# A change to a kernel

A Trainium2 kernel in Tile. Each change is traced through the code before it is run; then its result is given, and at the end why.

## The inputs

From the reference program:

~~~python
D_MODEL = 1024
BATCH = 1
SEQ = 1024
DEPTH = 1
DEC_BATCH = 1
DEC_SEQ = 64
PAST_LEN = 128
CHUNK = 64
PLE_DIM = 256
W_A = D_MODEL
N_BLOCKS_A = 16
BLOCK_A = W_A // N_BLOCKS_A
CONV_W = 4
LRU_C = 8.0
N_HEADS_B = 16
HEAD_DIM = 64
W_B = N_HEADS_B * HEAD_DIM
Q_BLOCK = 128
N_BRANCH = 2
D_IN_TOTAL = 2 * W_A + 4 * W_B + N_HEADS_B + N_BRANCH * D_MODEL
EPS = 1e-6
kernel_name = "hawk_fox_parallel_stream_step"
_drawn_inputs = setup_inputs
def setup_inputs(seed: int = 0) -> dict:
    key = jax.random.key(seed)
    ks = jax.random.split(key, 32)
    f32 = jnp.float32
    nrm = lambda k, shape, s=1.0: (jax.random.normal(k, shape, f32) * s)
    u_a = jax.random.uniform(ks[20], (DEPTH, W_A), f32, minval=0.9, maxval=0.999)
    a0 = u_a ** (1.0 / LRU_C)
    return {
        "x_prompt": nrm(ks[0], (BATCH, SEQ, D_MODEL)),
        "x_sample": nrm(ks[1], (DEC_BATCH, DEC_SEQ, D_MODEL)),
        "p_prompt": nrm(ks[2], (DEPTH, BATCH, SEQ, PLE_DIM)),
        "p_sample": nrm(ks[3], (DEPTH, DEC_BATCH, DEC_SEQ, PLE_DIM)),
        "cache_k": nrm(ks[4], (DEPTH, DEC_BATCH, PAST_LEN, N_HEADS_B, HEAD_DIM)),
        "cache_v": nrm(ks[5], (DEPTH, DEC_BATCH, PAST_LEN, N_HEADS_B, HEAD_DIM)),
        "cache_logf": jax.nn.log_sigmoid(3.0 + nrm(ks[6], (DEPTH, DEC_BATCH, PAST_LEN, N_HEADS_B))),
        "state_h": nrm(ks[7], (DEPTH, DEC_BATCH, W_A), 0.5),
        "state_conv": nrm(ks[8], (DEPTH, DEC_BATCH, CONV_W - 1, W_A)),
        "w_in": nrm(ks[9], (DEPTH, D_MODEL, D_IN_TOTAL), D_MODEL ** -0.5),
        "conv_w": nrm(ks[10], (DEPTH, CONV_W, W_A), 0.5),
        "conv_b": nrm(ks[11], (DEPTH, W_A), 0.01),
        "w_rg_a": nrm(ks[12], (DEPTH, N_BLOCKS_A, BLOCK_A, BLOCK_A), BLOCK_A ** -0.5),
        "b_rg_a": nrm(ks[13], (DEPTH, W_A), 0.01),
        "w_rg_x": nrm(ks[14], (DEPTH, N_BLOCKS_A, BLOCK_A, BLOCK_A), BLOCK_A ** -0.5),
        "b_rg_x": nrm(ks[15], (DEPTH, W_A), 0.01),
        "a_param": jnp.log(a0) - jnp.log1p(-a0),
        "b_f": 3.0 + nrm(ks[16], (DEPTH, N_HEADS_B), 0.5),
        "w_branch": nrm(ks[17], (DEPTH, N_BRANCH, W_A, D_MODEL), W_A ** -0.5),
        "w_o": nrm(ks[18], (DEPTH, D_MODEL, D_MODEL), D_MODEL ** -0.5),
        "g_pre": 1.0 + nrm(ks[19], (DEPTH, D_MODEL), 0.01),
        "g_post": 1.0 + nrm(ks[21], (DEPTH, D_MODEL), 0.01),
        "w_ple_gate": nrm(ks[22], (DEPTH, D_MODEL, D_MODEL), D_MODEL ** -0.5),
        "w_ple_proj": nrm(ks[23], (DEPTH, PLE_DIM, D_MODEL), PLE_DIM ** -0.5),
        "g_ple": 1.0 + nrm(ks[24], (DEPTH, D_MODEL), 0.01),
    }
def setup_inputs(seed=0):
    import zlib
    import numpy as np
    out = dict(_drawn_inputs(seed))
    spreads = {}
    factors = {'cache_logf': 14.419,
     'b_rg_a': 46.096,
     'b_rg_x': 42.548,
     'g_pre': 5.664,
     'g_post': 42.057,
     'g_ple': 64.0,
     'state_conv': 2.946,
     'conv_b': 5.969}
    for name, (base, spread) in spreads.items():
        noise = np.random.default_rng([zlib.crc32(name.encode()), seed]).standard_normal(out[name].shape)
        drawn = base * np.exp(spread * noise) if base else spread * noise
        out[name] = __import__('jax').numpy.asarray(drawn.astype(out[name].dtype))
    for name, factor in factors.items():
        out[name] = (out[name] * factor).astype(out[name].dtype)
    return out
~~~

## The kernel

This version passes the check below. Parts that the changes do not touch are left out, as marked.

~~~python
import heapq
from collections import deque
import concourse.bass as bass
import concourse.tile as tile
from concourse import mybir
F32 = mybir.dt.float32
F32R = mybir.dt.float32r
AF = mybir.ActivationFunctionType
ALU = mybir.AluOpType
AX = mybir.AxisListType
P = 128
D = 1024
KT = D // P
SEQ = 1024
DEC = 64
T = SEQ + DEC
NBLK = SEQ // P
PAST = 128
NH = 16
# ... lines 20 to 26 left out
CH = [(0, 364), (364, 364), (728, 360)]
# ... lines 28 to 32 left out
W_SC = 1092
# ... lines 34 to 43 left out
class Pool:
    def __init__(self, tc, **kw):
        self.guard = tc.tile_pool(**kw)
        self.pool = self.guard.__enter__()
    def tile(self, *a, **kw):
        return self.pool.tile(*a, **kw)
    def close(self):
        self.guard.__exit__(None, None, None)
def hybrid_step(tc, a, o):
# ... lines 53 to 55 left out
    def sb(name, bufs=1, side=None):
        kw = {"side": side} if side else {}
        return Pool(tc, name=name, bufs=bufs, reuse_waits="tile", **kw)
    def ps(name, bufs=1):
# ... lines 60 to 64 left out
    def sub(eng, out, in0, in1):
        return eng.tensor_tensor(out=out, in0=in0, in1=in1, op=ALU.subtract)
# ... lines 67 to 92 left out
    pool.affine_select(out=ident[:, :], in_=ident[:, :], compare_op=ALU.is_equal, fill=0.0,
# ... lines 94 to 96 left out
    for j in range(2):
        m = mask_s[j * HD:(j + 1) * HD, PAST:]
        pool.affine_select(out=m, in_=m, compare_op=ALU.is_ge, fill=NEG,
# ... lines 100 to 122 left out
    def half_log1p_exp_neg_abs(pl, x, w, name):
        e, s, q = (pl.tile([P, w], F32, name=f"{name}_{k}")[:, :] for k in "esq")
# ... lines 125 to 139 left out
    def passes(out, pairs):
        for i, ((ah, al), (bh, bl)) in enumerate(pairs):
            three(out, ah, al, bh, bl, i == 0, i == len(pairs) - 1)
    def passes_half(out, pairs):
        n = len(pairs)
        for i, (xhl, (bh, bl)) in enumerate(pairs):
            if i == 0:
                pe.matmul(out, xhl, bh, start=True, stop=False)
            pe.matmul(out[:DEC, :], xhl[:, :DEC], bl, start=False, stop=False)
            if i > 0:
                pe.matmul(out, xhl, bh, start=False, stop=(i == n - 1))
    def panel_steps(pl, wh, wl, xs, evac, chunks=CH):
        for c, (t0, n) in enumerate(chunks):
            acc = pl.tile([P, 512], F32, name="acc", tag="acc")
            for k in range(KT):
                three(acc[:, :n], wh[:, k, :], wl[:, k, :], xs[k][0][:, t0:t0 + n], xs[k][1][:, t0:t0 + n],
                      k == 0, k == KT - 1)
                if k == KT - 1:
                    evac(c, t0, n, acc[:, :n])
                yield
    def run(steps):
        for _ in steps:
            pass
    def chunk(steps):
        for _ in range(KT):
            next(steps)
    w_in = a["w_in"]
    w_br = a["w_branch"]
    order = tc.manual_schedule(engines={pe.engine})
    order.__enter__()
    wpool = sb("wpool", bufs=2)
    w_raw = wpool.tile([P, 2 * KT * P], F32, name="w_raw", bufs=1)
    raw_pair = w_raw.rearrange("p (k n) -> p k n", k=KT)
    raw_half = [w_raw[:, i * KT * P:(i + 1) * KT * P] for i in range(2)]
    def panels(src):
        return [src[..., i * P:(i + 1) * P] for i in range(2)]
    def cols(c, n=2):
        return w_in[:, c:c + n * P]
    gates = deque((cols(c + k * P), (d[k], d[k + 1])) for c, d in ((C_MA, d_ma), (C_MB, d_mb), (C_GB, d_gb))
                  for k in range(0, KT, 2))
    quads = [([cols(c + p * P)], ((t, p), (t, p + 1))) for p in range(0, NP, 2) for c, t in ((C_K, "k"), (C_Q, "q"))]
    some = [(cols(C_XA, 1), d_x0)] + [(cols(C_GA + k * P, 1), d_ga[k]) for k in GA_EARLY]
    for (s1, d1), (s2, d2) in (some[:2], some[2:]):
        quads.append(([s1, s2], (("r", d1), ("r", d2))))
    for _ in range(MORE):
        src, (d1, d2) = gates.pop()
        quads.append(([src], (("r", d1), ("r", d2))))
    gates[7] = cols(C_MB + (KT - 2) * P, 1), (d_mb[KT - 2],)
    n_gates = len(gates)
    branch_a = []
    for k in range(KT):
        branch_a += [("x", k + 1)] if k + 1 < KT else []
        branch_a += [("g", k)] if k not in GA_EARLY else []
    branch_a.insert(-1, ("f", KT - 1))
    later = deque([(cols({"x": C_XA, "g": C_GA, "f": C_MB}[t] + k * P, 1), ((t, k),)) for t, k in branch_a]
                  + [(w_br[i * D:(i + 1) * D, k * P:(k + 2) * P], ((t, k), (t, k + 1)))
                     for i, t in enumerate("ab") for k in range(0, KT, 2)])
    held_back = [True]
    n_single = [0]
    ahead = deque()
    def load_panel(dst, src, pin=lambda inst: inst):
        n = KT // 4
        for i in range(4):
            pin(sp.dma_start(dst[:, i * n:(i + 1) * n, :], src[i * n * P:(i + 1) * n * P].rearrange(
                "(k p) n -> p k n", p=P)))
    def look_ahead():
        while len(ahead) < 2:
            if held_back[0] and len(gates) <= n_gates - PLAIN // 2:
                return
            if not (gates or later):
                return
            src, tags = (gates or later)[0]
            if any(not e[3] and max(len(tags), e[4]) > 1 for e in ahead):
                return
            (gates or later).popleft()
            if len(tags) > 1:
                dst = raw_pair
                raws_ = panels(raw_pair)
            else:
                dst = raw_half[n_single[0] % 2].rearrange("p (k n) -> p k n", k=KT)
                raws_ = [dst]
                n_single[0] += 1
# ... lines 222 to 232 stand in the diff
                pool.dma_start(wl[:, :, :], raw, accum_op=ALU.add)
# ... lines 234 to 247 stand in the diff
        s = s or wpool.tile([P, GC], F32, name="st")
        copy_act(s[:, :n], z)
        act.dma_start(dst[:, t0:t0 + n], s[:, :n])
    mm = ps("mm", bufs=2)
    xpool = sb("xpool")
    XH = [xpool.tile([P, 4, T], F32R, name=f"xh{g}") for g in range(2)]
    XL = [xpool.tile([P, 4, T], F32R, name=f"xl{g}") for g in range(2)]
    xs = [(XH[k // 4][:, k % 4, :], XL[k // 4][:, k % 4, :]) for k in range(KT)]
    p1t = ps("p1t", bufs=2)
    p1v = ps("p1v", bufs=4)
    p1 = sb("p1")
    flp = sb("flp", side="right")
    fl = flp.tile([P, NBLK + 1, NH], F32, name="fl")
    lp = flp.tile([P, NH], F32, name="lp")
    bf = p1.tile([P, NH], F32, name="bf")
    x_src = [(a["x_prompt"][b * P:(b + 1) * P, :], P, b * P) for b in range(NBLK)]
    x_src.append((a["x_sample"], DEC, SEQ))
    wvh = p1.tile([P, KT, 1040], F32R, name="wvh")
    wvl = p1.tile([P, KT, 1040], F32R, name="wvl")
    wf_raw = p1.tile([P, KT, NH], F32, name="wf_raw")
    xsl = p1.tile([P, KT, P], F32R, name="xsl")
    p1x = sb("p1x")
    g_pre = p1x.tile([P, D], F32, name="g_pre")
    x_in = []
    x_nm = {}
    def load_x(b):
        src, n, _ = x_src[b]
        t = p1x.tile([P, D], F32, name="x_in", tag="x_in", bufs=2)
        sp.dma_start(t[:n, :], src)
        x_in.append(t)
    raws = {}
    def load_wv(k):
        if k in (3, 4):
            raw = raw_half[k - 3]
        else:
            raw = p1x.tile([P, D], F32, name="wv_raw", tag="wv_raw", bufs=3)
        sp.dma_start(raw[:, :], w_in[k * P:(k + 1) * P, C_V:C_V + D])
        raws[k] = raw
    def split_wv(k):
        raw = raws.pop(k)
        copy_act(wvh[:, k, :D], raw[:, :])
        sub(dve, wvl[:, k, :D], raw[:, :], f(wvh[:, k, :D]))
    def square_x(b):
        _, n, t0 = x_src[b]
        x = x_in[b]
        xn = p1x.tile([P, D], F32, name="xn", tag="xn", bufs=1)
        ss = tiny(n, "ss")
        act.activation(out=xn[:n, :], in_=x[:n, :], func=AF.Square, accum_out=ss)
        x_nm[b] = xn, ss
    def rstd_x(b):
        r = tiny(x_src[b][1], "r_r")
        rstd_of(x_nm[b][1], r, 1.0 / D)
        x_nm[b] = x_nm[b][0], r
    def scale_x(b):
        _, n, _ = x_src[b]
        x = x_in[b]
        xn, r = x_nm[b]
        for c in (slice(0, D // 2), slice(D // 2, D)):
            dve.scalar_tensor_tensor(out=xn[:n, c], in0=x[:n, c], scalar=r, in1=g_pre[:n, c],
                                     op0=ALU.mult, op1=ALU.mult)
        x_nm[b] = xn
    def norm_x(b):
        square_x(b)
        rstd_x(b)
        scale_x(b)
    def turn_x(b):
        _, n, t0 = x_src[b]
        xn = x_nm.pop(b)
        for g in range(2):
            tp = p1t.tile([P, 4, P], F32, name="tp", tag="tp")
            for j in range(4):
                k = 4 * g + j
                pe.transpose(tp[:, j, :n], xn[:n, k * P:(k + 1) * P], ident[:n, :n])
            h, l = XH[g][:, :, t0:t0 + n], XL[g][:, :, t0:t0 + n]
            copy_act(h, tp[:, :, :n])
            sub(dve, l, tp[:, :, :n], f(h))
            if n == DEC:
                pool.tensor_copy(xsl[:, 4 * g:4 * g + 4, :DEC], f(h))
                pool.tensor_copy(xsl[:, 4 * g:4 * g + 4, DEC:], f(l))
    turned = {}
# ... lines 328 to 346 left out
    def turn_diag(b):
        x, dg = x_in[b], turned[b]
        turned[b] = [p1t.tile([P, 4, P], F32, name="tp", tag="tp") for _ in range(2)]
        for k in range(KT):
            pe.matmul(turned[b][k // 4][:, k % 4, :], x[:, k * P:(k + 1) * P], dg[:, :], start=True, stop=True)
    def x_hi(b, ks):
        for k in ks:
            copy_act(xs[k][0][:, b * P:(b + 1) * P], turned[b][k // 4][:, k % 4, :], scale=gT[:, k:k + 1])
    def x_lo(b, ks):
        for k in ks:
            h, l = (t[:, b * P:(b + 1) * P] for t in xs[k])
# ... lines 358 to 370 left out
    g_p = mm.tile([P, 512], F32, name="g_p", tag="acc")
# ... lines 372 to 378 left out
    pair = [[p1v.tile([P, 512], F32, name="vacc", tag="vacc") for _ in VCH]]
    pair.append([p1v.tile([P, 512], F32, name="vacc", tag="vacc"),
                 mm.tile([P, 512], F32, name="acc", tag="acc"), mm.tile([P, 512], F32, name="acc", tag="acc")])
    def rows(b, ks):
        for k in ks:
            xh, xl = (t[:, b * P:(b + 1) * P] for t in xs[k])
            for p in (0, 2, 1):
                for c, (_, w) in enumerate(VCH):
                    wh, wl = weights(k, c)
                    pe.matmul(pair[b][c][:, :w], xl if p == 2 else xh, wl if p == 1 else wh,
# ... lines 389 to 408 left out
    for ks in (range(2, 4), range(4, KT)):
        x_hi(0, ks)
        x_lo(0, ks)
# ... lines 412 to 423 left out
    at = 0
# ... lines 425 to 430 left out
    def evac_v(b, c, acc):
        _, n, t0 = x_src[b]
# ... lines 433 to 479 left out
    for b in range(2, NBLK + 1):
        _, n, t0 = x_src[b]
        for c, (_, w) in enumerate(VCH):
            acc = p1v.tile([P, 512], F32, name="vacc", tag="vacc")
            if b < NBLK:
                passes(acc[:, :w], [((xs[k][0][:, t0:t0 + P], xs[k][1][:, t0:t0 + P]), weights(k, c))
# ... lines 486 to 500 left out
        if b == 4:
# ... lines 502 to 508 left out
            for i, t in enumerate(blk(0, 1)):
                sp.dma_start(d_b12[i], f(t))
        elif b == 5:
# ... lines 512 to 515 left out
        if b == NBLK - 2:
            look_ahead()
            split_next(dve)
        elif b == NBLK - 1:
            plain_1 = panel()
# ... lines 521 to 526 left out
    def gate_panel(tag, w, room=lambda c: None):
        return panel_steps(mm, *w, xs, lambda c, t0, n, z: spill(tag[1], t0, n, z, room(c)))
# ... lines 529 to 534 left out
    def split_pair(i, raws_, got):
        a1, a2 = raws_
        a11, a12, a21, a22 = a1[:, :4, :], a1[:, 4:, :], a2[:, :4, :], a2[:, 4:, :]
        def split(pl, names, parts, bufs):
            n = 4 * len(names)
            sfx = "" if pl is wpool else str(n)
            wh = pl.tile([P, n, P], F32R, name="wh" + sfx, tag="wh" + sfx, bufs=bufs)
            wl = pl.tile([P, n, P], F32R, name="wl" + sfx, tag="wl" + sfx, bufs=bufs)
            for i_, x in enumerate(parts):
                ks_ = slice(4 * i_, 4 * i_ + x.shape[1])
                copy_act(wh[:, ks_, :], x)
                sub(dve, wl[:, ks_, :], x, f(wh[:, ks_, :]))
            for i_, name in enumerate(names):
                got[name] = wh[:, 4 * i_:4 * i_ + 4, :], wl[:, 4 * i_:4 * i_ + 4, :]
# ... lines 549 to 554 left out
        split(wpool, ("a11", "a12"), [a1[:, :, :]], 2)
        yield
        split(sp_, ("s2", "s3"), [s2, a21], 1)
        yield
        split(wpool, ("s1", "a22"), [s1, a22], 2)
        yield
        split(sp_, ("s4",), [s4], 1)
# ... lines 562 to 565 left out
    chunk(steps)
# ... lines 567 to 570 left out
    chunk(steps)
    split_half(ra, T2, 1)
    plain_2 = panel()
# ... lines 574 to 583 left out
    pairs.append(load_pair(1))
# ... lines 585 to 587 left out
    chunk(steps)
    next(first_split)
    chunk(steps)
# ... lines 591 to 598 left out
    def running_sums():
        tri = p1b.tile([P, P], F32, name="tri")
        pool.memset(tri[:, :], 1.0)
        pool.affine_select(out=tri[:, :], in_=tri[:, :], compare_op=ALU.is_ge, fill=0.0,
# ... lines 603 to 616 left out
        s_p = mm.tile([P, 512], F32, name="cum_p", tag="acc")
# ... lines 618 to 629 left out
        cs = p1b.tile([P, 2, NH], F32, name="cs")
        dve.tensor_copy(cs[:, 0, :], cs_p)
        dve.tensor_copy(cs[:DEC, 1, :], cs_p2[:DEC, :])
        yield
        yield
        for b in range(NBLK):
            ct = mm.tile([P, 512], F32, name="ct", tag="acc")[:NH, :P]
# ... lines 637 to 645 left out
        cs_t = mm.tile([P, 512], F32, name="cs_t", tag="acc")
        pe.transpose(cs_t[:NH, :PAST], cs[:, 0, :], ident[:, :])
        pe.transpose(cs_t[:NH, PAST:PAST + DEC], cs[:DEC, 1, :], ident[:DEC, :DEC])
# ... lines 649 to 677 left out
    def product(acc, a, b, first):
        (ah, al), (bh, bl) = a, b
        for k in range(4):
            for p, (l, r) in enumerate(((ah, bh), (ah, bl), (al, bh))):
                for c in range(2):
                    pe.matmul(acc[:, c, :CW], l[:, k, :], r[:, k, c * CW:(c + 1) * CW],
                              start=(first and k == 0 and p == 0), stop=(k == 3 and p == 2),
                              skip_group_check=not first)
    def keys_out(p, ss, c0, t0, blocks):
        cols = slice(p * P, (p + 2) * P)
        tp = mm.tile([P, 512], F32, name="tpk", tag="acc")
        c = c0
        for i, n in enumerate(blocks):
            for j, s in enumerate(ss):
                pe.transpose(tp[:n, (2 * i + j) * P:(2 * i + j + 1) * P], s[:, c:c + n], ident[:, :])
            c += n
        for i, n in enumerate(blocks):
            n_st[0] += 1
            st = (wpool.tile([P, GC], F32, name="st") if n_st[0] % 3 else
# ... lines 697 to 702 left out
    def put(kind, arg, z, in1, h):
# ... lines 704 to 722 left out
        if kind == "k":
            kept[arg, h] = s
            p = arg - arg % 2
            if (p, h) in kept and (p + 1, h) in kept:
                ss = [kept.pop((p + j, h)) for j in range(2)]
                c = 0
                for blocks in ((P, P), (P, P), (HT - 4 * P,)) if h == 0 else ((P, P), (P, SEQ - HT - 3 * P), (DEC,)):
                    owed.append((n_prod[0] + 1, lambda c=c, blocks=blocks: keys_out(p, ss, c, h * HT + c, blocks)))
                    c += sum(blocks)
    def seven(i, w, ahead_, last):
# ... lines 733 to 740 left out
        def part(name):
            return sp_.tile([P, 2, CW], F32, name=name, tag=name, bufs=1)[:, :, :]
# ... lines 743 to 747 left out
        p1 = part("p1_")
# ... lines 749 to 752 left out
        u2 = part("u2_")
        dve.tensor_tensor(out=u2, in0=zb, in1=p1, op=ALU.add)
        tcc, zc = bank()
        if last:
            mul(tcc, w["s1"], T1, True)
            for j, t in enumerate(blk(0, 1)):
# ... lines 759 to 763 left out
        u3 = part("u3_")
# ... lines 765 to 776 left out
    for i in range(len(quads)):
        nxt, w_nxt = None, {}
        last = i + 1 == len(quads)
        if not last:
            if i + 2 < len(quads):
                pairs.append(load_pair(i + 2))
# ... lines 783 to 791 left out
    first_fill = panel()
# ... lines 793 to 809 left out
    pool.affine_select(out=mask[:, SEQ - P:], in_=mask[:, SEQ - P:], compare_op=ALU.is_ge, fill=NEG,
                       base=0, pattern=[[-1, P]], channel_multiplier=1)
    LS = PAST + DEC
# ... lines 813 to 820 left out
    pool.affine_select(out=rows[:, :HD], in_=rows[:, :HD], compare_op=ALU.is_ge, fill=0.0,
                       base=3, pattern=[[0, HD]], channel_multiplier=-1)
    pool.affine_select(out=rows[:, HD:P], in_=rows[:, HD:P], compare_op=ALU.is_ge, fill=0.0,
# ... lines 824 to 837 left out
    def book(engine, at, ns, do=None):
# ... lines 839 to 868 left out
    def book_split():
        if ahead and ahead[0][2] is None:
            e = ahead[0]
            raw = e[1]
            wh = wpool.tile([P, KT, P], F32R, name="wh")
            wl = wpool.tile([P, KT, P], F32R, name="wl")
            e[2] = wh, wl
            def low():
                sub(dve, wl[:, :, :], raw, f(wh[:, :, :]))
                e[3] = True
                look_ahead()
            at = book("A", now[0] + 5000.0, A_W, lambda: copy_act(wh[:, :, :], raw))
            book("D", at, D_W, low)
    def filler():
        left = deque()
        nxt = first_fill
        while True:
# ... lines 886 to 890 left out
            (_, dst), w = nxt
            nxt = None
            book_split()
            def evac(c, t0, n, z, dst=dst):
# ... lines 895 to 897 left out
                left.append(book("A", now[0] + 497.0 + HOP_PE, A_ST, do))
            for _ in panel_steps(mm, *w, xs, evac):
# ... lines 900 to 920 left out
    def load_sample(p):
# ... lines 922 to 928 left out
        t["ks"] = [p2.tile([P, LS], F32R, name=f"ks{i}", tag=f"ks{i}", bufs=1) for i in "hl"]
        for i in range(2):
            sp.dma_start(f(t["ks"][i][:, PAST:]), d_k[i, p][:, SEQ:])
# ... lines 932 to 938 left out
        at = book("D", now[0] + HOP_PE, per(D_MAX, n), lambda: dve.tensor_tensor_reduce(
            out=s[:, :n], in0=s[:, :n], in1=m, scale=-1.0, scalar=-NEG, op0=ALU.add, op1=ALU.min, accum_out=nm))
        free = book("A", at, per(A_EXP, n), lambda: act.activation(
            out=pr[:, :n], in_=s[:, :n], func=AF.Exp, scale=-1.0, bias=nm, accum_out=sm))
        at = book("D", free, D_INV, lambda: dve.reciprocal(out=sm, in_=sm))
# ... lines 944 to 963 left out
    def turn(u, g, q2, pr):
# ... lines 965 to 975 left out
        for i, (kb, par) in enumerate(blocks):
# ... lines 977 to 981 left out
        at = book("A", now[0] + HOP_PE, per(A_HI, 512 - o0), high)
# ... lines 983 to 989 left out
    def values(u, g, h, q2):
# ... lines 991 to 996 left out
        for j in range(2):
# ... lines 998 to 1001 left out
            tc.declare_no_dep(pe.matmul(pv[:, :256], v, th[:, c], start=False, stop=(g == q2 and j == 1)).ins, high.ins,
                              reason="ordered through the low part")
# ... lines 1004 to 1008 left out
        def join():
            dve.tensor_tensor(out=y[:, :], in0=pv[:HD, :256], in1=lo[:, :], op=ALU.add)
            y_left.append((d_y[h // 2][(h % 2) * HD:(h % 2 + 1) * HD, q2 * 256:(q2 + 1) * 256], y))
            leave(1)
        at = book("A", now[0] + HOP_PE, A_LO, lambda: copy_act(lo[:, :], pv[HD:, :256]))
        v_free.popleft()
        v_free.append(book("D", at, D_Y, join))
    def sample_keys(p):
# ... lines 1017 to 1020 left out
        kh, kl = (x[:, :PAST] for x in t["ks"])
        at = book("A", now[0] + HOP_PE, per(A_HI, P), lambda: copy_act(kh, tp[:, :P]))
        return book("D", at, per(D_LO, P), lambda: sub(dve, kl, tp[:, :P], f(kh)))
    def sample_scores(p):
        t = smp[p]
        s = p2s.tile([P, 512], F32, name="s1", tag="s1")
        three(s[:, :LS], *(x[:, :] for x in qs + t["ks"]), True, False)
# ... lines 1028 to 1039 left out
        at = book("A", now[0] + HOP_PE, per(A_HI, P), lambda: copy_act(pt[:, 0, :], tp[:, :P]))
        return book("A", at - HOP, per(A_HI, P), lambda: copy_act(pt[:DEC, 1, :], tp[:DEC, P:2 * P]))
    def sample_values(p):
# ... lines 1043 to 1048 left out
        at = now[0] + HOP_PE
        for j in range(2):
            js = slice(j * HD, (j + 1) * HD)
            at = book("D", at, D_YS, lambda js=js: dve.tensor_copy(ys[js, :], pv[js, js]))
        book("D", at, 0.0, lambda: sp.dma_start(d_y[p][:, SEQ:], ys[:, :]))
        v_free.popleft()
        v_free.append(at)
# ... lines 1056 to 1059 left out
    for u, (h, q2) in enumerate(units):
        p = h // 2
        if u % UP == 0:
            t_q.append(("sk", p, 0))
# ... lines 1064 to 1067 left out
        if u % UP == 1:
            s_q.append(("ss", p, 0))
        if u % UP == 2:
            t_q.append(("st", p, 0))
            v_q.append(("sv", p, 0))
# ... lines 1073 to 1079 left out
    last_t = {u: ("t", u, q2) for u, (h, q2) in enumerate(units)}
# ... lines 1081 to 1102 left out
    def go(step):
        kind, x, i = step
        if kind == "s":
# ... lines 1106 to 1109 left out
            prs.setdefault(x, []).append(pr)
# ... lines 1111 to 1113 left out
            elif x % 4 == 3 and i == 1:
                load_head(h + 2)
        elif kind == "ss":
            s_free["s1"], due[step] = sample_scores(x)
        elif kind == "v":
# ... lines 1119 to 1122 left out
        elif kind == "sv":
# ... lines 1124 to 1126 left out
        else:
# ... lines 1128 to 1133 left out
            t_free.append(due[step])
# ... lines 1135 to 1141 left out
    fill = filler()
    while s_q or t_q or v_q:
        catch_up()
        times = [(i, ready(q[0])) for i, q in enumerate((s_q, t_q, v_q)) if q]
        times = [(i, at) for i, at in times if at is not None]
        best = next((i for i, at in times if at + SLACK <= now[0]), None)
        if best is None:
            if next(fill, False):
# ... lines 1150 to 1154 left out
    while next(fill, False):
# ... lines 1156 to 1163 left out
    mm.close()
    mm = ps("mm8", bufs=8)
    ypool = sb("ypool", side="right")
    ya = [tuple(ypool.tile([P, T], F32R, name=f"ya{i}{k}") for i in "hl") for k in range(5)]
    def shared(n, dt, name):
        return ypool.tile([P, T if n == "sg" else W_SC], dt, name=name, tag=f"{n}_e", bufs=1)
    lent = {n: shared(n, F32, f"{n}_e") for n in ("sg", "q", "u", "e", "x", "r")}
    p3 = sb("p3")
# ... lines 1172 to 1175 left out
    def room(name, k):
        if k in lent_k:
            return lent[name][:, :]
        return p3.tile([P, T if name == "sg" else W_SC], F32, name=name)[:, :]
    def recur_in(k):
        raw = wpool.tile([P, GC], F32, name="st")[:, :2 * P].rearrange("p (i n) -> p i n", i=2)
        gh = p3.tile([P, 2, P], F32R, name="g_h")
        gl = p3.tile([P, 2, P], F32R, name="g_l")
        pool.memset(raw[:, :, :], 0.0)
        for i, name in enumerate(("w_rg_a", "w_rg_x")):
# ... lines 1186 to 1188 left out
        xp = p3.tile([P, W_SC + 3], F32, name="xp")
        pool.memset(xp[:, 0:3], 0.0)
        pool.memset(xp[:, W_SC + 2:W_SC + 3], 0.0)
# ... lines 1192 to 1198 left out
        def evac(c, t0, n, z):
# ... lines 1200 to 1203 left out
        tag, w = panel()
        assert tag == ("x", k)
        return panel_steps(mm, *w, xs, evac)
    mixed = {}
    def convolve(k):
# ... lines 1209 to 1211 left out
        pool.tensor_copy(fin[:, 3:6, k], xp[:, W_SC - 1:W_SC + 2])
        u = room("u", k)
        dve.tensor_scalar(out=u, in0=xp[:, 0:W_SC], scalar1=cv(V_CW, k), scalar2=cv(V_CB, k),
                          op0=ALU.mult, op1=ALU.add)
        for tap in range(1, 4):
            dve.scalar_tensor_tensor(out=u, in0=xp[:, tap:tap + W_SC], scalar=cv(V_CW + tap * KT, k),
# ... lines 1218 to 1220 left out
    def split_u(k):
        u = us[k]
        uh = p3.tile([P, W_SC], F32R, name="uh")
        ul = p3.tile([P, W_SC], F32R, name="ul", tag="ul")
        copy_act(uh[:, :], u)
        sub(dve, ul[:, :], u, f(uh[:, :]))
        us[k] = u, uh, ul
    def gate(k):
        (u, uh, ul), (gh, gl) = us.pop(k), gws.pop(k)
        x, r = room("x", k), room("r", k)
        for i, dst, bias in ((1, x, V_BX), (0, r, V_BA)):
            for c in range(3):
                cs_ = slice(c * GC, (c + 1) * GC)
                acc = mm.tile([P, 512], F32, name="gacc", tag="acc")
                three(acc[:, :GC], gh[:, i, :], gl[:, i, :], uh[:, cs_], ul[:, cs_], True, True)
                act.activation(out=dst[:, cs_], in_=acc[:, :GC], func=AF.Sigmoid, bias=cv(bias, k))
        sig[k] = x, r
        mixed[k] = u
    def mix_u(k):
        x, u = sig[k][0], mixed.pop(k)
        dve.tensor_tensor(out=x, in0=x, in1=u, op=ALU.mult)
    def decay(k):
        x, r = sig[k]
        col = slice(k, k + 1)
        e = room("e", k)
        act.activation(out=e, in_=r, func=AF.Exp, scale=nsp8[:, col])
        act.activation(out=r, in_=r, func=AF.Tanh, scale=sp4[:, col])
        eq[k] = e
    def decay_a(k):
        e, t = eq[k], sig[k][1]
        q = room("q", k)
        dve.scalar_tensor_tensor(out=q, in0=e, scalar=1.0, in1=t, op0=ALU.add, op1=ALU.mult)
        dve.tensor_scalar(out=q, in0=q, scalar1=-1.0, scalar2=1.0, op0=ALU.mult, op1=ALU.add)
        dve.memset(q[:, SEQ:SEQ + 3], 0.0)
        eq[k] = e, q
    def set_sigmoid():
        act.activation(out=warm[:, :], in_=warm[:, :], func=AF.Sigmoid)
    def root(k):
        r = sig[k][1]
        act.activation(out=r, in_=r, func=AF.Sqrt)
    def state_in(k):
        (x, r), (e, q) = sig[k], eq[k]
        dve.scalar_tensor_tensor(out=r, in0=e, scalar=1.0, in1=r, op0=ALU.add, op1=ALU.mult)
        dve.tensor_tensor(out=x, in0=x, in1=r, op=ALU.mult)
        dve.tensor_copy(x[:, SEQ + 2:SEQ + 3], cv(V_H0, k))
    def scan(k):
        col = slice(k, k + 1)
        (x, r), (e, q) = sig.pop(k), eq.pop(k)
        dve.tensor_tensor_scan(out=e, data0=q, data1=x, initial=0.0, op0=ALU.mult, op1=ALU.add)
        pool.tensor_copy(fin[:, 6, col], e[:, SEQ - 1:SEQ])
        pool.tensor_copy(fin[:, 7, col], e[:, W_SC - 2:W_SC - 1])
        states[k] = r, e
    def state(k):
        state_in(k)
        scan(k)
    def output(k):
        sg, (r, e) = silus.pop(k), states.pop(k)
        if k == 5:
            y = p3.tile([P, W_SC + 3], F32, name="xp")[:, :W_SC]
        elif k == 7:
            y = room("r", 0)
        else:
            y = r if k in lent_k else sg
        outs[k] = y
        dve.tensor_tensor(out=y[:, :SEQ], in0=e[:, :SEQ], in1=sg[:, :SEQ], op=ALU.mult)
        dve.tensor_tensor(out=y[:, SEQ:T], in0=e[:, SEQ + 3:SEQ + 3 + DEC], in1=sg[:, SEQ:T], op=ALU.mult)
    def split_y(k):
        y = outs.pop(k)[:, :T]
        copy_act(ya[k][0][:, :T], y)
        sub(dve, ya[k][1][:, :T], y, f(ya[k][0][:, :T]))
    def own_gate(k):
        sg = silus[k] = room("sg", k)
        def evac(c, t0, n, z):
            c_ = slice(t0, t0 + n)
            act.activation(out=sg[:, c_], in_=z, func=AF.Sigmoid)
            dve.tensor_tensor(out=sg[:, c_], in0=z, in1=sg[:, c_], op=ALU.mult)
        if k in GA_EARLY:
            sp.dma_start(sg[:, :T], d_ga[k])
            return None
        tag, w = panel()
        assert tag == ("g", k)
        return panel_steps(mm, *w, xs, evac)
    def early_gate(k):
        sg = silus[k]
        s = room("q", 0)
# ... lines 1306 to 1318 stand in the diff
                if evac:
                    evac(c, t0, n, self.accs[c][:, :n])
    seq = tc.manual_schedule(engines={act.engine, dve.engine})
    seq.__enter__()
    recur_in(0)
    xa = recur_in(1)
    convolve(0)
    split_u(0)
    run(xa)
    for k in range(0, KT - 2, 2):
        for n in range(k, min(k + 2, 4)):
            copy_weights(n)
        ga = own_gate(k)
        if k == 0:
            chunk(ga)
        gate(k)
        convolve(k + 1)
        mix_u(k)
        if k:
            early_gate(k - 1)
        if k:
            split_y(k - 2)
            chunk(ga)
        split_u(k + 1)
        chunk(ga)
        if k:
            state(k - 1)
            output(k - 1)
        run(ga)
        own_gate(k + 1)
        xa = recur_in(k + 2)
        chunk(xa)
        chunk(xa)
        if k:
            split_y(k - 1)
        run(xa)
        gate(k + 1)
        convolve(k + 2)
        mix_u(k + 1)
        decay(k)
        xa = recur_in(k + 3)
        split_u(k + 2)
        decay_a(k)
        chunk(xa)
        decay(k + 1)
        decay_a(k + 1)
        chunk(xa)
        root(k)
        root(k + 1)
        set_sigmoid()
        state(k)
        output(k)
        run(xa)
    k = KT - 2
    ga = own_gate(k)
    gate(k)
    convolve(k + 1)
    mix_u(k)
    split_u(k + 1)
    split_y(k - 2)
    chunk(ga)
    chunk(ga)
    state(k - 1)
    run(ga)
# ... lines 1383 to 1391 stand in the diff
    decay(k)
    decay_a(k)
# ... lines 1394 to 1406 stand in the diff
    scan(k + 1)
    output(k + 1)
    ya.append((shared('x', F32R, 'yah6'), shared('q', F32R, 'yal6')))
    split_y(6)
    ya.append((shared('e', F32R, 'yah7'), shared('sg', F32R, 'yal7')))
# ... lines 1412 to 1422 stand in the diff
    yb = [tuple(ybpool.tile([P, T], F32R, name=f"yb{i}{k}") for i in "hl") for k in range(KT)]
    p4 = sb("p4", bufs=2)
    def branch_b(k):
        t = p4.tile([P, T], F32, name="yb_in")
        z = p4.tile([P, T], F32, name="gb_in")
        s = p4.tile([P, T], F32, name="gb_s", bufs=1)
        sp.dma_start(t[:, :], d_y[k])
        sp.dma_start(z[:, :], d_gb[k])
        act.activation(out=s[:, :], in_=z[:, :], func=AF.Sigmoid)
        pool.tensor_tensor(out=t[:, :], in0=t[:, :], in1=z[:, :], op=ALU.mult)
        dve.tensor_tensor(out=t[:, :], in0=t[:, :], in1=s[:, :], op=ALU.mult)
        h, l = yb[k]
        copy_act(h[:, :], t[:, :])
        sub(dve, l[:, :], t[:, :], f(h[:, :]))
    def gate_in(pl, src):
        g = pl.tile([P, T], F32, name="gate", tag="gate", bufs=2)
        sp.dma_start(g[:, :], src)
        act.activation(out=g[:, :], in_=g[:, :], func=AF.Sigmoid)
        return g
    g_next = gate_in(p4, d_ma[0])
    for of in range(KT):
        g = g_next
        if of + 1 < KT:
            g_next = gate_in(p4, d_ma[of + 1])
        def evac_a(c, t0, n, z):
            s = wpool.tile([P, GC], F32, name="st")
            dve.tensor_tensor(out=s[:, :n], in0=z, in1=g[:, t0:t0 + n], op=ALU.mult)
# ... lines 1450 to 1455 stand in the diff
            run(panel_steps(mm, *w, ya, evac_a))
        branch_b(of)
        if of == 2:
            ft_p = mm.tile([P, 512], F32, name="ft_p", tag="acc")
            pe.transpose(ft_p[:64, :P], fin.rearrange("p s k -> p (s k)"), ident[:, :])
            ft = p4.tile([64, P], F32, name="ft", bufs=1)
            dve.tensor_copy(ft[:, :], ft_p[:64, :P])
            at = 0
            for name, n in (("conv_prompt", 24), ("conv_sample", 24), ("h_prompt", 8), ("h_sample", 8)):
                sp.dma_start(o[name], ft[at:at + n, :])
                at += n
    p4.close()
    ypool.close()
    PAIRS = NBLK // 2
    d_t = dram.tile([3, P, 4 * NW], F32, name="d_t")
    def slot(pl, i):
        return tuple(pl.tile([P, 4, NW], F32R, name=f"sl{i}{c}")[:, :, :] for c in "hl")
    late = sb("late", side="right")
    X = [slot(late, i) for i in range(3)]
    mx = [late.tile([P, KT, 2 * P], F32, name=f"mx{p}") for p in range(PAIRS)]
    mx_s = late.tile([P, KT, DEC], F32, name="mx_s")
    ring = sb("ring", bufs=4, side="right")
    p5 = sb("p5")
    def held_w(i, j):
        return d_w[2 * i + j].rearrange("p (k n) -> p k n", k=4)
    def stored(i):
        return d_t[i].rearrange("p (k n) -> p k n", k=4)
    def split_slot(s):
        h, l = s
        for ks in (slice(0, 2), slice(2, 4)):
            copy_act(h[:, ks, :], f(l[:, ks, :]))
            sub(dve, l[:, ks, :], f(l[:, ks, :]), f(h[:, ks, :]))
    def form(x):
        h = ring.tile([P, 4, P], F32R, name="ah", tag="ah")[:, :, :]
        l = ring.tile([P, 4, P], F32R, name="al", tag="al")[:, :, :]
        copy_act(h, x)
        sub(dve, l, x, f(h))
        return h, l
    def prepare(step):
        (b11h, b11l), (t1h, t1l), (b21h, b21l) = X
        if step == 0:
            for dst, i, j in ((b11l, 0, 0), (t1l, 0, 1), (b11h, 1, 1), (b21l, 1, 0)):
                sp.dma_start(f(dst), held_w(i, j))
        elif 2 <= step < 6:
            k = step - 2
            b11, b12, b22, b21 = (f(t)[:, k, :] for t in (b11l, t1l, b11h, b21l))
            t3, t1, t2 = (p5.tile([P, NW], F32, name="scr", tag="scr", bufs=3)[:, :] for _ in range(3))
            sub(dve, t3, b22, b12)
            sp.dma_start(stored(1)[:, k, :], t3)
            sub(dve, t1, b12, b11)
            sub(dve, t2, b22, t1)
            sp.dma_start(stored(0)[:, k, :], t2)
            copy_act(t1h[:, k, :], t1)
            sub(dve, t1l[:, k, :], t1, f(t1h[:, k, :]))
            sub(dve, t1, b21, t2)
            sp.dma_start(stored(2)[:, k, :], t1)
        elif step == 6:
            split_slot(X[0])
            split_slot(X[2])
    def places(of, t0, n):
        for p in range(PAIRS + 1):
            lo, hi = max(t0, 2 * P * p), min(t0 + n, 2 * P * (p + 1))
            if lo < hi:
                yield lo - t0, hi - t0, (mx[p] if p < PAIRS else mx_s)[:, of, lo - 2 * P * p:hi - 2 * P * p]
    wanted = deque((of, c) for of in range(KT) for c in range(len(CH)))
    gated = deque()
    def gate_ahead():
        while wanted and len(gated) < 2:
            of, c = wanted.popleft()
            t0, n = CH[c]
            g = p5.tile([P, GC], F32, name="gate", tag="gate", bufs=2)
            m = p5.tile([P, GC], F32, name="ma_in", tag="ma_in", bufs=2)
            sp.dma_start(g[:, :n], d_mb[of][:, t0:t0 + n])
            sp.dma_start(m[:, :n], d_mix[of][:, t0:t0 + n])
            act.activation(out=g[:, :n], in_=g[:, :n], func=AF.Sigmoid)
            gated.append((g, m))
    gate_ahead()
    for of in range(KT):
        def evac_b(c, t0, n, z):
            g, m = gated.popleft()
            s = wpool.tile([P, GC], F32, name="st")
            dve.tensor_tensor(out=s[:, :n], in0=z, in1=g[:, :n], op=ALU.mult)
            for lo, hi, dst in places(of, t0, n):
                dve.tensor_tensor(out=dst, in0=s[:, lo:hi], in1=m[:, lo:hi], op=ALU.add)
            gate_ahead()
        tag, w = panel()
        assert tag == ("b", of)
        prepare(of)
        run(panel_steps(mm, *w, yb, evac_b))
    p5.close()
    ybpool.close()
    wpool.close()
    mm.close()
# ... lines 1549 to 1563 left out
    def tmp(name, bufs=1):
# ... lines 1565 to 1571 left out
    for i, name in enumerate(("T2", "T3", "T4")):
# ... lines 1573 to 1589 left out
    def times(acc, a_, b_, first):
        (ah, al), (bh, bl) = a_, b_
        for k in range(4):
            for i, (l, r) in enumerate(((ah, bh), (ah, bl), (al, bh))):
                pe.matmul(acc, l[:, k, :], r[:, k, :], start=(first and k == 0 and i == 0),
                          stop=(k == 3 and i == 2), skip_group_check=not first)
    def times_half(acc, x, b_, first):
        bh, bl = b_
        n = bh.shape[1]
        for k in range(n):
            two = [(acc[:DEC, :], x[:, k, :DEC], bl[:, k, :]), (acc, x[:, k, :], bh[:, k, :])]
            if first and k == 0:
                two.reverse()
            for i, (out, l, r) in enumerate(two):
                pe.matmul(out, l, r, start=(first and k == 0 and i == 0),
                          stop=(k == n - 1 and i == 1), skip_group_check=not first)
# ... lines 1606 to 1619 left out
    class Pair:
        def __init__(self, p):
            self.p, self.forms, self.ready = p, seven_forms(p), deque()
            self.acc = {}
        def make(self):
            self.ready.append(next(self.forms))
        def step(self, i):
            key = {0: "a", 1: "c", 2: "a", 3: "b", 4: "d", 5: "e", 6: "c"}[i]
            first = key not in self.acc
            if first:
                self.acc[key] = bank()
            times(self.acc[key], self.ready.popleft(), W[ORDER[i]], first)
# ... lines 1632 to 1639 left out
        def drain(self, i):
# ... lines 1641 to 1644 left out
            elif i == 2:
                self.put(0, 0, acc["a"], None)
            elif i == 3:
                self.u2 = tmp("u2")
                dve.tensor_tensor(out=self.u2, in0=acc["b"], in1=self.p1, op=ALU.add)
            elif i == 4:
# ... lines 1651 to 1653 left out
            elif i == 5:
                self.put(1, 0, acc["e"], self.u3)
            elif i == 6:
                self.put(0, 1, acc["c"], self.u2)
    mxs = sc.tile([P, KT, P], F32R, name="mxs")
    def split_sample():
        for i in range(2):
            ks = slice(4 * i, 4 * i + 4)
            copy_act(mxs[:, ks, :DEC], mx_s[:, ks, :])
            sub(dve, mxs[:, ks, DEC:], mx_s[:, ks, :], f(mxs[:, ks, :DEC]))
# ... lines 1664 to 1669 left out
    def load_res(b):
        src, n, _ = x_src[b]
# ... lines 1672 to 1682 left out
    def load_pin(b):
        _, n, t0 = x_src[b]
        pin = pins[b] = hpool.tile([P, PLE], F32, name="pe_in", tag="pe_in", bufs=2)
        sp.dma_start(pin[:n, :], a["p_prompt"][t0:t0 + n, :] if b < NBLK else a["p_sample"])
    def turn_h(b, pl=None):
# ... lines 1688 to 1693 left out
        for g in range(3):
            ks_ = range(4 * g, min(4 * g + 4, 10))
            tp = bank().rearrange("p (k n) -> p k n", k=4)
            for i, k in enumerate(ks_):
# ... lines 1698 to 1706 left out
    def quarter(s, q):
        wh, wl = (t.rearrange("p k n -> p (k n)").rearrange("p (k n) -> p k n", k=KT) for t in s)
        for i in range(2):
# ... lines 1710 to 1713 left out
            copy_act(wh[:, ks_, :], raw)
            sub(dve, wl[:, ks_, :], raw, f(wh[:, ks_, :]))
        return wh, wl
# ... lines 1717 to 1728 left out
    for at, (q, i) in enumerate(steps6):
# ... lines 1730 to 1732 left out
        owed6.append((q, i))
        for q_, i_ in list(owed6):
            if i_ != 2 or made[0] > max(j for j, s in enumerate(steps6) if s[0] is q_ and s[1] == 4):
# ... lines 1736 to 1739 left out
        elif at == 2:
            split_slot(W["T3"])
        elif at == 4:
            split_slot(W["T4"])
        elif at == 6:
            split_slot(W["B22"])
        elif at == 8:
            split_sample()
        elif at == 12:
            load_res(0)
        elif at == 16:
# ... lines 1751 to 1753 left out
        elif at == 20:
# ... lines 1755 to 1758 left out
        elif at == 21:
            wg.append(quarter(W["B11"], 0))
# ... lines 1761 to 1766 left out
        elif at == 22:
# ... lines 1768 to 1770 left out
            wg.append(quarter(W["T1"], 1))
        elif at == 23:
            wg.append(quarter(W["B21"], 2))
        elif at == 25:
            wg.append(quarter(W["T2"], 3))
        elif at == 26:
# ... lines 1777 to 1780 left out
    p7_.append(p7)
# ... lines 1782 to 1792 left out
    mm = bank_pool
    def product(b, acc, k0, pairs):
        th, tl = ops[b]
        _, n, _ = x_src[b]
        if n == P:
            passes(acc, [((th[:, k0 + k, :], tl[:, k0 + k, :]), w) for k, w in enumerate(pairs)])
            return acc
        passes_half(acc, [(th[:, k0 + k, :], w) for k, w in enumerate(pairs)])
# ... lines 1801 to 1804 left out
    def gate_q(b, ple, q):
        n = x_src[b][1]
        acc = mm.tile([P, 512], F32, name="acc7", tag="q")
        z = product(b, acc[:, :QW], 0, [(wg[q][0][:, k, :], wg[q][1][:, k, :]) for k in range(KT)])
        act.activation(out=ple[:n, q * QW:(q + 1) * QW], in_=z[:n, :], func=AF.Sigmoid)
    def proj_q(b, ple, q):
        n = x_src[b][1]
        qc = slice(q * QW, (q + 1) * QW)
        acc = mm.tile([P, 512], F32, name="acc7p", tag="q")
        z = product(b, acc[:, :QW], KT, [(wph[:, k, qc], wpl[:, k, qc]) for k in range(2)])
        return lambda: dve.tensor_tensor(out=ple[:n, qc], in0=z[:n, :], in1=ple[:n, qc], op=ALU.mult)
    def y_out(b):
        _, n, t0 = x_src[b]
# ... lines 1818 to 1831 left out
    for i7, b in enumerate(B7[:-1]):
        ples[i7] = p7.tile([P, D], F32, name="ple")
        for q in range(NQ):
# ... lines 1835 to 1837 left out
            elif q == 1:
# ... lines 1839 to 1892 left out
def kernel(**inputs):
# ... lines 1894 to 1902 left out
    for name, shape, _ in _OUTS:
# ... lines 1904 to 1907 left out
    return tuple(_np.asarray(r.results[0][f"out_{name}"]).reshape(shape) for name, _, shape in _OUTS)
~~~

## The check

Each version is built for the chip and then run in the instruction-level simulator with its race detector on. The run must end, and the outputs must be finite and agree with the reference within bounds. A version can fail by a data race, a semaphore race, a deadlock, NaN or inf, wrong values, a read of memory that it has not written, or a refusal by the build. The simulator fills memory that was never written with NaN and refuses most reads of bytes that still belong to an earlier tile. Tile gives a tile its slot at its first write; tiles of one tag take their slots in the order in which the code first writes them, while other ready work may be reordered; a deadlock over slots is found when the kernel is built. The race detector takes semaphore waits and drains, with what follows from them, as order. Queue order serves between TensorE's matmuls and transposes, except in the row-tile case below; on another engine it does not order a compute instruction's write after an earlier compute instruction's read, whatever the distance. It also counts as data races, when nothing orders them, two engines on one PSUM bank and 32-partition quadrant, reads included; two matmuls from different row tiles of one tiling mode into one bank and quadrant; and two Pool instructions in which different Q7 cores both read or both write the same 16 partitions, the cores being counted from each operand's start partition. A wait on an engine's compute instruction covers its earlier compute instructions. Most reads of SBUF or PSUM bytes last written under another tensor's name are refused, padding included.

## Change 1, to the kernel above

~~~diff
--- before.py
+++ after.py
@@ -222,11 +222,10 @@
             load_panel(dst, src, tc.keep_in_program_order)
             for tag, raw in zip(tags, raws_):
                 ahead.append([tag if isinstance(tag, tuple) else ("r", tag), raw, None, False, len(tags)])
-    def split_next(eng):
+    def split_next(eng, rooms=None):
         if ahead and ahead[0][2] is None:
             raw = ahead[0][1]
-            wh = wpool.tile([P, KT, P], F32R, name="wh")
-            wl = wpool.tile([P, KT, P], F32R, name="wl")
+            wh, wl = rooms or (wpool.tile([P, KT, P], F32R, name=n) for n in ("wh", "wl"))
             copy_act(wh[:, :, :], raw)
             if ahead[0][0][0] in "xgf":
                 copy_act(wl[:, :, :], f(wh[:, :, :]), -1.0)
@@ -234,14 +233,14 @@
             else:
                 sub(eng, wl[:, :, :], raw, f(wh[:, :, :]))
             ahead[0][2:4] = (wh, wl), True
-    def panel(eng=None):
+    def panel(eng=None, rooms=None):
         look_ahead()
         if not ahead:
             return None
         split_next(eng or dve)
         tag, _, w, *_ = ahead.popleft()
         look_ahead()
-        split_next(eng or dve)
+        split_next(eng or dve, rooms)
         look_ahead()
         return tag, w
     def spill(dst, t0, n, z, s=None):
@@ -1306,13 +1305,16 @@
         act.activation(out=s[:, :T], in_=sg, func=AF.Sigmoid)
         dve.tensor_tensor(out=sg, in0=s[:, :T], in1=sg, op=ALU.mult)
     class Held:
-        def __init__(self, want, xs):
-            got, self.w = panel()
+        def __init__(self, want, xs, rooms=None):
+            got, self.w = panel(rooms=rooms)
             assert got == want
             self.xs = xs
-            self.accs = [mm.tile([P, 512], F32, name="held", tag="acc") for _ in CH]
-        def part(self, ks, evac=None):
-            for c, (t0, n) in enumerate(CH):
+            self.accs = {}
+        def part(self, ks, evac=None, cs=range(len(CH))):
+            for c in cs:
+                t0, n = CH[c]
+                if c not in self.accs:
+                    self.accs[c] = mm.tile([P, 512], F32, name="held", tag="acc")
                 for k in ks:
                     three(self.accs[c][:, :n], self.w[0][:, k, :], self.w[1][:, k, :],
                           self.xs[k][0][:, t0:t0 + n], self.xs[k][1][:, t0:t0 + n], k == 0, k == KT - 1)
@@ -1383,9 +1385,9 @@
     tag, w = panel()
     assert tag == ("f", KT - 1)
     fill = panel_steps(mm, *w, xs, lambda c, t0, n, z: spill(d_mb[KT - 1], t0, n, z))
+    chunk(fill)
     early_gate(k - 1)
     output(k - 1)
-    chunk(fill)
     gate(k + 1)
     run(fill)
     ga = own_gate(k + 1)
@@ -1394,13 +1396,16 @@
     decay(k + 1)
     decay_a(k + 1)
     mix_u(k + 1)
-    first = [Held(("a", 0), ya)]
+    rooms = [p3.tile([P, W_SC], F32R, name=n, tag=n)[:, :D].rearrange("p (k n) -> p k n", k=KT) for n in ("uh", "ul")]
+    first = [Held(("a", 0), ya, rooms)]
     root(k)
     root(k + 1)
     set_sigmoid()
     state(k)
     output(k)
+    first.append(Held(("a", 1), ya))
     run(ga)
+    first.append(Held(("a", 2), ya))
     state_in(k + 1)
     ya.append((shared('u', F32R, 'yah5'), shared('r', F32R, 'yal5')))
     split_y(5)
@@ -1412,11 +1417,12 @@
     split_y(7)
     seq.__exit__(None, None, None)
     first[0].part(range(5))
-    first.append(Held(("a", 1), ya))
     first[1].part(range(5))
+    first[2].part(range(5), cs=(0, 1))
     for i in (5, 6):
-        for h in first:
+        for h in first[:2]:
             h.part([i])
+        first[2].part([i], cs=(0, 1))
     p3.close()
     xpool.close()
     ybpool = sb("ybpool")
@@ -1450,6 +1456,9 @@
             sp.dma_start(d_mix[of][:, t0:t0 + n], s[:, :n])
         if of < 2:
             first[of].part([KT - 1], evac_a)
+        elif of == 2:
+            first[2].part([KT - 1], evac_a, (0, 1))
+            first[2].part(range(KT), evac_a, (2,))
         else:
             tag, w = panel()
             assert tag == ("a", of)
~~~

### Trace

1. The diff in order.
 - `split_next(eng, rooms=None)`: `wh, wl = rooms or (wpool.tile(...))`, so a split may go to given buffers.
 - `panel(eng, rooms)`: only the second `split_next`, the one for the following panel, gets the rooms.
 - `Held`: `accs` is now a dict filled in `part` (tag "acc" of mm8), and `part` takes `cs`.
 - `chunk(fill)` moves before `early_gate(k - 1)`.
 - The tail: new p3 tiles "uh" and "ul", viewed as `[P, KT, P]`. `Held(("a",0), ya, rooms)` stays in place, `Held(("a",1))` now stands before `run(ga)`, and a new `Held(("a",2))` stands after it. All are ahead of `seq.__exit__`.
 - After the exit: `first[2]` parts with `cs=(0, 1)`.
 - Output loop: a new `of == 2` branch.

2. Moved `chunk(fill)`. It issues the 24 matmuls of chunk 0 plus a spill through `copy_act` and tag "st", before `early_gate(5)`... with k = 6, `early_gate(k - 1)` is `early_gate(5)`. The fill's weights are f7, already split. It needs one mm bank of eight. Nothing it reads is written by `early_gate` or `output`. Closed.

3. Banks. Are there more than eight live? `first[0]` takes 3, `first[1]` 3 and `first[2]` 2, which makes 8. They are first written in `part`, after the exit. At of = 0, `part([KT - 1], evac_a)` needs no new bank and frees three. At of = 2, chunk 2 takes a fresh one after six have been freed. The `ft_p` transpose comes after that. Start and stop: chunks 0 and 1 have k 0..4, 5, 6, 7, and chunk 2 has `range(KT)`, each with start at 0 and stop at 7. The sums are complete.

4. Rooms: shape and previous owner. `p3.tile([P, W_SC])[:, :D]` is 1024 columns of F32R, rearranged to [P, 8, 128], which matches `raw`. The earlier uh/ul of `split_u(7)` are read by `gate(k + 1)`, issued before. The new tiles are written in full over the columns that are read: `copy_act(wh)`, then `sub` or the other printed branch. Closed for the start of their life; the end is taken up in step 8.

5. Which panels are in `ahead` at the tail? The end of `later` is f7, g7 (from `insert(-1)`), then pairs (a0,a1), (a2,a3), and so on.
 - `panel()` for f7: pops f7, splits g7, and the last `look_ahead` loads the pair (a0,a1). `ahead` = [g7, a0, a1].
 - `own_gate(k + 1)`: pops g7, splits a0. `ahead` = [a0, a1].
 - `Held(a0, rooms)`: pops a0. `look_ahead` is blocked by a1, which is unsplit with e[4] = 2. a1 is split into the rooms, then (a2,a3) is loaded. `ahead` = [a1, a2, a3].
 - `Held(a1)`: pops a1, then splits a2 with no rooms. `ahead` = [a2, a3].
 - `Held(a2)`: the first `split_next` sees a2 already split. It pops a2, `look_ahead` is blocked by a3, and the second `split_next` splits a3 with no rooms.

6. The slots of tag "wh" in wpool (`bufs=2`; "wl" likewise). Call them S0 and S1. f7 is in S0 and g7 in S1. a0 takes S0 after `run(fill)` has read f7. a2 takes S1 after g7. Is a2 a deadlock, since its split stands before `run(ga)`? ACT is held by `tc.manual_schedule(engines={act.engine, dve.engine})`, so `copy_act` of a2 blocks ACT until the ga matmuls have read g7. Those need xs, g7's weights and three banks. The gate and fill banks are evacuated by ACT/DVE work issued earlier, and the held banks are not written yet. PE can finish all three chunks of ga without any evacuation, since eight banks exist. S1 is released, so this suspicion closes.

7. a3 is the next write under tag "wh". Live at that point are a0 in S0 and a2 in S1. Which can be released? a2 is last read at of = 2. a0 is last read by `first[0].part([KT - 1], evac_a)` at of = 0. That call reads `self.xs[7]`, which is `ya[7]`. `ya[7]` is appended after `split_y(6)` and written by `split_y(7)`: `copy_act(ya[k][0][:, :T], y)` on ACT. In the printed order `Held(("a", 2), ya)` stands before `state_in(k + 1)`, `split_y(5)`, `split_y(6)` and `split_y(7)`, all inside `seq`. ACT is therefore in program order: `copy_act(wh of a3)` first, `copy_act(ya[7])` after. The cycle is:
 - the a3 copy waits for the release of a0's slot;
 - that release waits for the k = 7 matmuls of `first[0]`;
 - those wait for ya[7];
 - ya[7] waits on ACT behind the a3 copy.
 
 Could the rooms have removed a0 or a2 from wpool? No: `rooms` reaches only the split of the following panel inside `Held(a0)`, which is a1. Could a3 be unloaded? No, it shares the load of a2, and `split_next` tests only `ahead[0][2] is None`. Does the earlier version meet the same demand? There `Held(a1)` stood after `seq.__exit__`, so its split of a2 into a0's slot came after `split_y(7)` and was free to be scheduled later. The new version moves a third wpool split inside the fixed order. The cycle does not depend on timing.

8. Life of the rooms. `p3.close()` comes after the parts for 5 and 6, yet `first[1].part([KT - 1], evac_a)` at of = 1 still reads a1's weights for k = 7 from "uh" and "ul". ybpool and p4 are opened afterwards and may take those bytes. Whether the builder extends the release over that read is not shown. This is a possible second fault, ranking below the cycle.

9. Weighing. Accumulation flags, bank counts and the moved `chunk(fill)` hold. The split of a3 needs a third wpool slot while a0 and a2 are held, and ACT's fixed order puts the writer of ya[7] behind it. That is certain on every schedule and is found when slots are assigned. The read after `p3.close()` would matter only if the build got past this. The forecast is a deadlock over wpool slots at build.

Verdict before the run: it deadlocks (chance of passing: 4 in 100).

### Result

The version deadlocked.

~~~text
DeadlockException: Deadlock detected!
Tile wh_12382 (needed by I-12384, InstActivation from kernel.py::64) is waiting for a slot of tag 'wh' (without tag= or offset=, a tile's tag is its name) of pool 'wpool' (bufs=2); all of that tag's slots are held by wh_12261, wh_12297.
If the tiles on a line above must be live at the same time, raise bufs= for their tag or give some of them another tag.
  line 1914, in kernel: with tile.TileContext(nc) as tc:
~~~

## Trying a fix

Step 7 found this cycle: wh_12382 is a3, and wh_12261 and wh_12297, holding both bufs=2 slots, are a0 and a2. The third Held must follow `seq.__exit__`, keeping a2's split early. Step 8's a1 reads must precede `p3.close()`, so they move too.

~~~diff
--- before.py
+++ after.py
@@ -1406,5 +1406,4 @@
     first.append(Held(("a", 1), ya))
     run(ga)
-    first.append(Held(("a", 2), ya))
     state_in(k + 1)
     ya.append((shared('u', F32R, 'yah5'), shared('r', F32R, 'yal5')))
@@ -1419,4 +1418,5 @@
     first[0].part(range(5))
     first[1].part(range(5))
+    first.append(Held(("a", 2), ya))
     first[2].part(range(5), cs=(0, 1))
     for i in (5, 6):
@@ -1424,4 +1424,5 @@
             h.part([i])
         first[2].part([i], cs=(0, 1))
+    first[1].part([KT - 1])
     p3.close()
     xpool.close()
@@ -1456,5 +1457,5 @@
             sp.dma_start(d_mix[of][:, t0:t0 + n], s[:, :n])
         if of < 2:
-            first[of].part([KT - 1], evac_a)
+            first[of].part([KT - 1] if of == 0 else [], evac_a)
         elif of == 2:
             first[2].part([KT - 1], evac_a, (0, 1))
~~~

The copy of a3 now comes after `split_y(7)` and outside the fixed ACT order, so ya[7], the k = 7 matmuls of `first[0]` and the release of a0 can precede it. `first[1]` ends its sums before its rooms close; an empty `part` at of = 1 only evacuates. Eight banks remain the peak. The remaining risk is a hidden conflict over slots or closed pools; it weighs less than the mended cycle. Chance of passing: 83 in 100.

The patched version passed the check.

The run confirms that the cycle is gone; it was not run on a chip. The patch cures the fault and gives up a3's split inside the fixed order. "The third Held must follow `seq.__exit__`" is too strong: `panel` could skip that split instead. "Step 8's a1 reads must precede `p3.close()`" is unproven, and that hunk may add more order than needed.

## Why change 1 failed

A tile takes its slot at its first write, and tiles of one tag are first written in code order; both come from the check's text. A third live tile under a tag with two slots therefore waits for a last reader, and nothing that reader needs may stand behind the waiting write in a fixed engine order. Before the change, the split that needed a0's slot was made by `Held(("a", 1), ya)` after `seq.__exit__`, so `split_y(7)` came ahead of it.

On a chip. The build stops while the instructions are being ordered, so no program exists and nothing reaches a chip.

The trace in hindsight. Step 7 decided it, and the deciding steps 5 and 7 hold: the queue contents recount correctly, and the rooms take only a1. Step 6's view that a2's split before `run(ga)` closes is borne out, since the patched version keeps that split there and passed. Step 8 left a second doubt, the reads of a1's weights after `p3.close()`. The patched version moves those reads ahead of the close, so its run does not show whether they were a fault; the message names only the wpool slots. The body of `copy_act` is in left-out lines, so step 7 takes its engine from the name; the message, which names an InstActivation, agrees.

To carry over. When a helper prefetches one panel further than the one requested, count the prefetched tile against `bufs` at each call moved inside a fixed engine order, and check whether the last reader of the slot it needs depends on something later in that same order.
